# A change to a kernel

A Trainium2 kernel in Tile. Each change is traced through the code before it is run; then its result is given, and at the end why.

## The inputs

From the reference program:

~~~python
D_MODEL = 2048
BATCH = 1
SEQ = 512
DEPTH = 1
DEC_BATCH = 8
DEC_SEQ = 16
PAST_LEN = 256
CHUNK = 64
MIX_WIDTH = D_MODEL
CONV_WIDTH = MIX_WIDTH // 2
CONV_KERNEL = 31
CONV_STATE = CONV_KERNEL - 1
HG_WIDTH = MIX_WIDTH - CONV_WIDTH
HG_HEAD_DIM = 128
HG_HEADS = HG_WIDTH // HG_HEAD_DIM
HG_BLOCK = CHUNK // 4
D_FF = ((8 * D_MODEL + 767) // 768) * 256
IN_COLS = 2 * CONV_WIDTH + 4 * HG_WIDTH
SPLITS = [CONV_WIDTH, 2 * CONV_WIDTH, 2 * CONV_WIDTH + HG_WIDTH,
          2 * CONV_WIDTH + 2 * HG_WIDTH, 2 * CONV_WIDTH + 3 * HG_WIDTH]
ALPHA = (2.0 * DEPTH) ** 0.25
BETA = (8.0 * DEPTH) ** -0.25
LN_EPS = 1e-5
kernel_name = "hymba_conformer_hgrn2_stream_step"
_first_inputs = setup_inputs
_narrow_inputs = setup_inputs
~~~

The reference program's inputs, by name, type and shape:

~~~text
x_prompt: float32 [1, 512, 2048]
x_sample: float32 [8, 16, 2048]
cache_conv: float32 [1, 8, 30, 1024]
state_hgrn: float32 [1, 8, 8, 128, 128]
w_in: float32 [1, 2048, 6144]
b_in: float32 [1, 6144]
w_dw: float32 [1, 31, 1024]
b_dw: float32 [1, 1024]
conv_norm_g: float32 [1, 1024]
conv_norm_b: float32 [1, 1024]
hg_lower_bounds: float32 [2, 1024]
hg_norm_g: float32 [1, 128]
w_out: float32 [1, 2048, 2048]
ln1_g: float32 [1, 2048]
ln1_b: float32 [1, 2048]
w_gate: float32 [1, 2048, 5632]
w_up: float32 [1, 2048, 5632]
w_down: float32 [1, 5632, 2048]
ln2_g: float32 [1, 2048]
ln2_b: float32 [1, 2048]
~~~

## The kernel

This version passes the check below. Parts that the changes do not touch are left out, as marked.

~~~python
from collections import deque
from contextlib import ExitStack
import numpy as np
import concourse.bass as bass
import concourse.tile as tile
from concourse import mybir
from concourse._compat import with_exitstack
F32 = mybir.dt.float32
F32R = mybir.dt.float32r
U8 = mybir.dt.uint8
AF = mybir.ActivationFunctionType
ALU = mybir.AluOpType
AX = mybir.AxisListType
PSUM = bass.MemoryType.PSUM
P = 128
D = 2048
KD = D // P
NTOK = 640
TH = NTOK // 2
SEQ = 512
NB = 8
LB = 16
CW = 1024
CT = CW // P
TAPS = 31
HIST = TAPS - 1
HEADS = 8
DFF = 5632
FT = DFF // P
QUADS = FT // 2
PAIRS_OUT = KD // 2
DOWN = (1, 2, 6, 7, 4, 5, 3)
EARLY = 20
ALPHA = 2.0 ** 0.25
EPS = 1e-5
DEFER = 4
NORM_AT = 6
PRODUCTS = ((1, 2), (6, 7), (5, 3), (4,))
STORED = ((4,), (6, 7), (5, 3))
BUDGET = 2.5
PER_TRANSFER = 72
SHARE = 0.8
SPARE = 1.8
MIXERS = "c0 c1 h0 c2 h1 c3 c4 h2 c5 h3 c6 c7 h4 h5 h6 h7".split()
LEVELS = (2, 4, 8, 16, 32, 64)
C_BIN = 0
C_WDW = C_BIN + 48
C_BDW = C_WDW + CT * TAPS
C_CNG = C_BDW + CT
C_CNB = C_CNG + CT
C_LB = C_CNB + CT
C_NG = C_LB + 2 * HEADS
C_L1G = C_NG + 1
C_L1B = C_L1G + KD
C_L2G = C_L1B + KD
C_L2B = C_L2G + KD
NPAR = C_L2B + KD
M_ID = 0
M_ONES = M_ID + P
M_PAIRS = M_ONES + P
M_STREAM = M_PAIRS + P
NCON = M_STREAM + NB
@with_exitstack
def kernel_body(ctx, tc, xT, cacheT, s_in, w_in, w_out, w_last, w_gate, w_up, w_down,
                               params, consts, masks, yT, conv_p, hg_p, conv_s, hg_s):
    nc = tc.nc
    vec, act, pool, pe = nc.vector, nc.scalar, nc.gpsimd, nc.tensor
    cp = ctx.enter_context(tc.tile_pool(name="cp", bufs=1))
    wp = ctx.enter_context(tc.tile_pool(name="wp", bufs=3))
    xp = ctx.enter_context(tc.tile_pool(name="xp", bufs=1))
    tp = ctx.enter_context(tc.tile_pool(name="tp", bufs=4))
    sp = ctx.enter_context(tc.tile_pool(name="sp", bufs=2))
    dp = ctx.enter_context(tc.tile_pool(name="dp", bufs=1, space=bass.MemoryType.DRAM))
    psum = ExitStack()
    pg = psum.enter_context(tc.tile_pool(name="pg", bufs=2, space=PSUM))
    ph = psum.enter_context(tc.tile_pool(name="ph", bufs=2, space=PSUM))
    def psg():
        return pg.tile([P, 2, 512], F32, tag="g", name="psg")
    def psd():
        return ph.tile([P, 2, 512], F32, tag="h", name="psd")
    def psh():
        return ph.tile([P, 1024], F32, tag="h", name="psh")
    def tmp(shape=(P, NTOK)):
        return tp.tile(list(shape), F32, tag="tmp", name="tmp")
    ctx.enter_context(tc.manual_schedule(engines={mybir.EngineType.PE, mybir.EngineType.DVE, mybir.EngineType.Activation}))
    mixer = ExitStack()
    hp = mixer.enter_context(tc.tile_pool(name="hp", bufs=1))
    par = cp.tile([P, NPAR], F32, name="par")
    con = cp.tile([P, NCON], F32, name="con")
    msk = cp.tile([P, len(LEVELS), P // 2], U8, name="msk")
    def col(i):
        return par[:, i:i + 1]
    ident = con[:, M_ID:M_ID + P]
    ones = con[:, M_ONES:M_ONES + P]
    pairs = con[:, M_PAIRS:M_PAIRS + P]
    smask = con[:, M_STREAM:M_STREAM + NB]
    eps = cp.tile([P, 1], F32, name="eps")
    vec.memset(eps, EPS)
    warm = cp.tile([P, 1], F32, name="warm")
    def load_constants():
        nc.sync.dma_start(par, params)
        nc.sync.dma_start(con, consts)
        mraw = hp.tile([P, len(LEVELS), P // 2], F32, tag="s0", name="mraw")
        nc.sync.dma_start(mraw, masks)
        pool.tensor_copy(msk, mraw)
    lanes = []
    fillers = deque()
    credit = [0.0]
    def tick(budget=BUDGET):
        credit[0] = min(credit[0], 0.0) + budget
        for g in list(lanes):
            try:
                credit[0] -= next(g)
            except StopIteration:
                lanes.remove(g)
        while fillers and credit[0] > 0:
            cost = fill()
            if cost is None:
                break
            credit[0] -= cost
    def fill():
        try:
            return next(fillers[0])
        except StopIteration:
            fillers.popleft()
            return 0.0
    def finish(g):
        for _ in g:
            pass
    def part(src, hi, lo, lows=None):
        act.copy(hi, src)
        low = lambda: vec.tensor_tensor(lo, src, hi.bitcast(F32), op=ALU.subtract)
        lows.append(low) if lows is not None else low()
    def columns(w, n=4):
        hi, lo = w
        return [(hi[:, P * q:P * (q + 1)], lo[:, P * q:P * (q + 1)]) for q in range(n)]
    feed = deque()
    sources = deque()
    ready = deque()
    lows = deque()
    rings = deque([wp] * 3)
    def take(ahead=None):
        if ahead is None:
            ahead = len(rings) - 1
        while (feed or sources) and len(ready) <= ahead:
            if not sources:
                sources.append(feed.popleft()())
            src = sources.popleft()
            n = src.shape[-1]
            hi, lo = (rings[0].tile([P, 512], F32R, tag=tag, name=tag, bufs=3 if rings[0] is wp else 1)[:, :n]
                      for tag in ("hi", "lo"))
            rings.rotate(-1)
            part(src, hi, lo, lows)
            if feed:
                sources.append(feed.popleft()())
            ready.append(columns((hi, lo), n // P))
        while len(lows) > len(ready) - 1:
            lows.popleft()()
        return ready.popleft()
    def settle():
        while lows:
            lows.popleft()()
    def feed_weights(*srcs, offset=2500):
        raws = []
        def width(src):
            return src.shape[-1] * (src.shape[1] if len(src.shape) == 3 else 1)
        def raw():
            if not raws:
                with tc.high_priority(offset=offset):
                    t = wp.tile([P, 1024], F32, tag="raw", name="raw")
                    j = 0
                    for src in srcs:
                        out = t[:, j:j + width(src)]
                        if len(src.shape) == 3:
                            out = out.rearrange("p (j c) -> p j c", c=P)
                        nc.sync.dma_start(out, src)
                        j += width(src)
                raws.append(t)
            return raws[0]
        total = sum(width(src) for src in srcs)
        for j in range(0, total, 512):
            w = min(512, total - j)
            feed.append(lambda j=j, w=w: raw()[:, j:j + w])
    def split(kt, half, src, lows=None):
        t = xp.tile([P, 2, TH], F32R, tag=f"x{kt}_{half}", name="x")
        part(src, t[:, 0], t[:, 1], lows)
        return t[:, 0], t[:, 1]
    background = deque()
    since = [0]
    def mac(out, w, x, start, stop):
        since[0] += 3 * len(x)
        if since[0] >= PER_TRANSFER and background:
            since[0] = 0
            background.popleft()()
        for ps, (xh, xl) in zip(out, x):
            pe.matmul(ps, w[0], xh, start=start, stop=False)
            pe.matmul(ps, w[0], xl, start=False, stop=False)
        for ps, (xh, xl) in zip(out, x):
            pe.matmul(ps, w[1], xh, start=False, stop=stop)
    def gemm(xs, out, done, each=None):
        for u in range(4):
            ws = take()
            for q in range(4):
                kt = 4 * u + q
                mac(out, ws[q], xs[kt], kt == 0, kt == KD - 1)
            tick()
            settle()
            if u == 3:
                credit[0] -= done() or 0.0
            if each:
                each(u)
    xs = {}
    def load_x(kt):
        t = tmp()
        with tc.high_priority(offset=5000):
            nc.sync.dma_start(t, xT[:, kt])
        xs[kt] = [split(kt, h, t[:, TH * h:TH * (h + 1)]) for h in range(2)]
# ... lines 218 to 235 left out
    lbt = cp.tile([P, 5 * HEADS], F32, name="lbt")
    lm, e0, e1, lb, oml = (lbt[:, HEADS * i:HEADS * (i + 1)] for i in range(5))
    def lower_bounds():
        l0, l1 = par[:, C_LB:C_LB + HEADS], par[:, C_LB + HEADS:C_LB + 2 * HEADS]
        vec.tensor_tensor(lm, l0, l1, op=ALU.max)
        vec.tensor_tensor(e0, l0, lm, op=ALU.subtract)
        vec.tensor_tensor(e1, l1, lm, op=ALU.subtract)
        act.activation(e0, e0, AF.Exp)
        act.activation(e1, e1, AF.Exp)
        vec.tensor_tensor(e1, e0, e1, op=ALU.add)
        vec.reciprocal(e1, e1)
        vec.tensor_tensor(lb, e0, e1, op=ALU.mult)
        vec.tensor_scalar(oml, lb, -1.0, 1.0, op0=ALU.mult, op1=ALU.add)
    def log_rsqrt(dst, v):
        act.activation(dst, v, AF.Ln)
        yield 0.0
        act.activation(dst, dst, AF.Exp, scale=-0.5)
    def newton(dst, v, scr):
        vec.tensor_tensor(scr, dst, dst, op=ALU.mult)
        vec.scalar_tensor_tensor(scr, scr, -0.5, v, op0=ALU.mult, op1=ALU.mult)
        vec.scalar_tensor_tensor(dst, scr, 1.5, dst, op0=ALU.add, op1=ALU.mult)
    def both(ps):
        return ps[:, :, :TH]
    def by_half(t):
        return t.rearrange("p (h n) -> p h n", h=2)
    HALF = QUADS * P
    s_d = {i: [dp.tile([P, HALF], F32, name=f"s{i}_{p}") for p in range(PAIRS_OUT)] for i in (5, 7, 6, 3)}
    def quarter_of(p, r, c):
        return w_down[2 * p + r, :, HALF * c:HALF * (c + 1)]
    def sum_weights(out, src, accumulate):
        for j in range(2):
            o, i = (t[:, HALF // 2 * j:HALF // 2 * (j + 1)] for t in (out, src))
            if accumulate:
                background.append(lambda o=o, i=i: pool.dma_start(o, i, accum_op=ALU.add))
            else:
                background.append(lambda o=o, i=i: pool.dma_start(o, i))
    def weight_sums():
        for terms in (lambda p: [(5, quarter_of(p, 1, 0), quarter_of(p, 1, 1)),
                                 (7, quarter_of(p, 0, 0), quarter_of(p, 1, 0))],
                      lambda p: [(6, s_d[5][p], quarter_of(p, 0, 0))],
                      lambda p: [(3, s_d[6][p], quarter_of(p, 0, 1))]):
            for n in range(2):
                for p in range(PAIRS_OUT):
                    for i, *two in terms(p):
                        sum_weights(s_d[i][p], two[n], n == 1)
    mixed = {}
    def new_mixed(i):
        if i % 2 == 0:
            mixed[i // 2, "pair"] = xp.tile([P, 2, NTOK], F32, tag=f"mx{i // 2}", name="mx")
        mixed[i] = mixed[i // 2, "pair"][:, i % 2]
        return mixed[i]
    def conv_tile(c):
# ... lines 288 to 290 left out
        u = hp.tile([P, HIST + SEQ], F32, tag="u", name="u", bufs=2)
        us = hp.tile([P, NB, HIST + LB], F32, tag="us", name="us", bufs=2)
        pool.memset(u[:, :HIST], 0.0)
        hist = tmp((P, NB, HIST))
        pool.dma_start(hist, cacheT[c])
        pool.tensor_copy(us[:, :, :HIST], hist)
        def streams(ap):
            return ap.rearrange("p (b l) -> p b l", b=NB)
        def gate():
            act.activation(by_half(cv), both(pb), AF.Sigmoid, bias=col(C_BIN + CT + c))
        def glu():
            for out, a, g in ((u[:, HIST:HIST + TH], pa[:, 0, :TH], cv[:, :TH]),
                              (u[:, HIST + TH:], pa[:, 1, :SEQ - TH], cv[:, TH:SEQ]),
                              (us[:, :, HIST:], streams(pa[:, 1, SEQ - TH:TH]), streams(cv[:, SEQ:]))):
                vec.scalar_tensor_tensor(out, a, col(C_BIN + c), g, op0=ALU.add, op1=ALU.mult)
            st = tmp((P, HIST * (NB + 1)))
            pool.tensor_copy(st[:, :HIST], u[:, SEQ:])
            pool.tensor_copy(streams(st[:, HIST:]), us[:, :, LB:])
            pool.dma_start(conv_p[c], st[:, :HIST])
            pool.dma_start(conv_s[c], st[:, HIST:])
            fillers.append(conv_taps(c, u, us))
            return 1.0
        oa, ob = [pa[:, 0, :TH], pa[:, 1, :TH]], [pb[:, 0, :TH], pb[:, 1, :TH]]
        if c == 0:
            first_pair([oa, ob])
            gate()
            glu()
        else:
            gemm(xs, ob, gate)
            gemm(xs, oa, glu)
    taps_done = [0]
    def conv_taps(c, u, us):
        cv = mixed[c]
        yp, ys = cv[:, :SEQ], cv[:, SEQ:].rearrange("p (b l) -> p b l", b=NB)
        w0 = C_WDW + c * TAPS
        for j in range(TAPS):
            for y, x in ((yp, u[:, j:j + SEQ]), (ys, us[:, :, j:j + LB])):
                if j == 0:
                    vec.tensor_scalar(y, x, col(w0), col(C_BDW + c), op0=ALU.mult, op1=ALU.add)
                else:
                    vec.scalar_tensor_tensor(y, x, col(w0 + j), y, op0=ALU.mult, op1=ALU.add)
            yield 0.93
        conv_sum(c)
        taps_done[0] += 1
        yield 0.7
    csum = sp.tile([P, NTOK], F32, tag="sums", name="csum")
    def conv_sum(c):
        if c == 1:
            vec.tensor_tensor(csum, mixed[0], mixed[1], op=ALU.add)
        elif c > 1:
            vec.tensor_tensor(csum, csum, mixed[c], op=ALU.add)
    def mean_of(t, out, n):
        for i in range(0, n, TH):
            j = i // TH
            pe.matmul(out[:, 512 * j:512 * j + TH], ones, t[:, i:i + TH], start=True, stop=True)
    def conv_norm():
        yield 0.0
        mean = psh()
        mean_of(csum, mean, NTOK)
        mv, *spare = [sp.tile([P, NTOK], F32, tag=tag, name="cn") for tag in ("xr", "xr", "sums")]
        act.activation(by_half(mv), by_half_ps(mean), AF.Copy, scale=float(D // CW))
        yield 0.0
        for c in range(CT + 2):
            if c < CT:
                vec.tensor_tensor(mixed[c], mixed[c], mv, op=ALU.subtract)
            if c == 2:
                vec.tensor_copy(csum, spare[0])
            elif c > 2:
                vec.tensor_tensor(csum, csum, spare[c % 2], op=ALU.add)
            if 0 < c <= CT:
                act.activation(spare[(c - 1) % 2], mixed[c - 1], AF.Square)
            yield 1.4
        var = psh()
        mean_of(csum, var, NTOK)
        rs, (v, sc) = csum, spare
        act.activation(by_half(v), by_half_ps(var), AF.Identity, bias=eps, scale=float(D // CW))
        yield from log_rsqrt(rs, v)
        yield 0.0
        newton(rs, v, sc)
        yield 2.2
        for c in range(CT + 2):
            if c < CT:
                vec.tensor_tensor(mixed[c], mixed[c], rs, op=ALU.mult)
            if c > 1:
                vec.tensor_tensor(mixed[c - 2], mixed[c - 2], spare[c % 2], op=ALU.mult)
            if 0 < c <= CT:
                for func, out in ((AF.Sigmoid, spare[(c - 1) % 2]), (AF.Identity, mixed[c - 1])):
                    act.activation(out, mixed[c - 1], func, bias=col(C_CNB + c - 1), scale=col(C_CNG + c - 1))
            yield 1.4
    def by_half_ps(ps):
        return ps.rearrange("p (h n) -> p h n", h=2)[:, :, :TH]
    qm = hp.tile([P, NB, P], F32, name="qm")
    pool.memset(qm, 0.0)
    def silu_from(ps, dst, bias):
        sg = tmp()
        act.activation(by_half(sg), both(ps), AF.Sigmoid, bias=bias)
        vec.scalar_tensor_tensor(by_half(dst), both(ps), bias, by_half(sg), op0=ALU.add, op1=ALU.mult)
    def wide(tag):
        return sp.tile([P, NTOK], F32, tag=tag, name=tag, bufs=1)
    def blk(t, c):
        return t[:, P * c:P * (c + 1)]
    def chunks(t, n):
        return t[:, :P * n].rearrange("p (c t) -> p c t", t=P)
    def transposed(src, dst=None):
        ps = psh()
        for c in range(5):
            pe.transpose(blk(ps, c), blk(src, c), ident)
        if dst is not None:
            act.copy(dst, ps[:, :NTOK])
        return ps
    def head(h, each=None):
        nt = 2 * CT + h
        s0 = hp.tile([P, NB, P], F32, tag="s0", name="s0")
        pool.dma_start(s0, s_in[:, h].rearrange("b k v -> k b v"))
        f, k, q, late = wide("a0"), wide("a1"), wide("a2"), {}
        def out():
            ps = psg()
            return ps, [ps[:, 0, :TH], ps[:, 1, :TH]]
        def forget():
            sf = tmp()
            act.activation(by_half(sf), both(pf), AF.Sigmoid, bias=col(C_BIN + nt + HEADS))
            vec.tensor_scalar(f, sf, oml[:, h:h + 1], lb[:, h:h + 1], op0=ALU.mult, op1=ALU.add)
            vec.tensor_scalar(k, f, -1.0, 1.0, op0=ALU.mult, op1=ALU.add)
            return 0.8
        def query():
            silu_from(pq, q, col(C_BIN + nt))
            lanes.append(recurrence(h, f, k, q, s0, late))
            return 0.8
        def value():
            late["v"] = wide("a4")
            act.activation(by_half(late["v"]), both(pi), AF.Identity, bias=col(C_BIN + nt + 2 * HEADS))
        def output_gate():
            late["g"] = wide("a7")
            silu_from(pgt, late["g"], col(C_BIN + nt + 3 * HEADS))
            return 0.8
        pf, o = out()
        gemm(xs, o, forget)
        pq, o = out()
        gemm(xs, o, query)
        pi, o = out()
        gemm(xs, o, value)
        pgt, o = out()
        gemm(xs, o, output_gate, each)
    def recurrence(h, f, k, q, s0, late):
        a = wide("a3")
        def upper(t, c, m):
            return blk(t, c).rearrange("p (b two m) -> p b two m", two=2, m=m)[:, :, 1]
        ps = psh()
        for c in range(5):
            even = blk(q, c).rearrange("p (b two) -> p b two", two=2)[:, :, 0]
            pe.matmul(blk(ps, c)[:, :P // 2], blk(k, c), even, start=True, stop=True)
        fv, kv, qv = (t.rearrange("p (b two) -> p b two", two=2) for t in (f, k, q))
        vec.tensor_tensor(kv[:, :, 0:1], kv[:, :, 0:1], fv[:, :, 1:2], op=ALU.mult)
        yield -0.5
        for c in range(5):
            odd = blk(q, c).rearrange("p (b two) -> p b two", two=2)[:, :, 1]
            pe.matmul(blk(ps, c)[:, P // 2:], blk(k, c), odd, start=True, stop=True)
        by_pair = a.rearrange("p (c b two) -> p c two b", two=2, b=P // 2)
        for two in range(2):
            vec.tensor_tensor(by_pair[:, :, two], chunks(ps, 5)[:, :, P // 2 * two:P // 2 * (two + 1)],
                              pairs[:, P // 2 * two:P // 2 * (two + 1)].unsqueeze(1).to_broadcast([P, 5, P // 2]),
                              op=ALU.mult)
        tt = hp.tile([P, NTOK], F32, tag="tt", name="tt")
        t = tt[:, :NTOK // 2]
        vec.tensor_tensor(t.unsqueeze(2), fv[:, :, 0:1], fv[:, :, 1:2], op=ALU.mult)
        vec.tensor_tensor(qv[:, :, 0:1], qv[:, :, 0:1], fv[:, :, 0:1], op=ALU.mult)
        vec.tensor_tensor(qv[:, :, 1:2], qv[:, :, 1:2], t.unsqueeze(2), op=ALU.mult)
        off = NTOK // 2
        yield 0.9
        vt, kt = wide("a6"), wide("a5")
        for i, m in enumerate(LEVELS):
            if m == 16:
                transposed(late["v"], vt)
            nblk = 5 if m < LB else 4
            n = P * nblk
            ps = psh()
            for c in range(nblk):
                pe.matmul(ps[:, P // 2 * c:P // 2 * (c + 1)], blk(k, c), upper(q, c, m), start=True, stop=True)
            by_block = {"m": m, "b": P // (2 * m)}
            vec.copy_predicated(
                a[:, :n].rearrange("p (c b two m) -> p c b two m", two=2, **by_block)[:, :, :, 1],
                msk[:, i].rearrange("p (b m) -> p b m", m=m).unsqueeze(1).to_broadcast([P, nblk, P // (2 * m), m]),
                ps[:, :n // 2].rearrange("p (c b m) -> p c b m", **by_block))
            nb = n // (2 * m)
            tv = t[:, :2 * nb].rearrange("p (b two) -> p b two", two=2)
            kv = k[:, :n].rearrange("p (b two m) -> p b two m", two=2, m=m)[:, :, 0]
            qv = q[:, :n].rearrange("p (b two m) -> p b two m", two=2, m=m)[:, :, 1]
            vec.tensor_tensor(kv, kv, tv[:, :, 1:2].to_broadcast([P, nb, m]), op=ALU.mult)
            vec.tensor_tensor(qv, qv, tv[:, :, 0:1].to_broadcast([P, nb, m]), op=ALU.mult)
            t2 = tt[:, off:off + nb]
            off += nb
            vec.tensor_tensor(t2.unsqueeze(2), tv[:, :, 0:1], tv[:, :, 1:2], op=ALU.mult)
            if m == 8:
                t16 = t2
                pool.tensor_copy(stream_blocks(qm), q[:, SEQ:].rearrange("p (b l) -> p b l", b=NB))
            t = t2
            yield 0.3
        t128 = t
        vms = []
        for g in range(2):
            vm = tmp((P, 4, P))
            vec.tensor_tensor(vm, blk(vt, 4).unsqueeze(1).to_broadcast([P, 4, P]),
                               smask[:, 4 * g:4 * g + 4].unsqueeze(2).to_broadcast([P, 4, P]), op=ALU.mult)
            vms.append(vm)
        transposed(k, kt)
        yield -0.5
        pk, pks = psh(), psh()
        for c in range(4):
            pe.matmul(blk(pk, c), blk(kt, c), blk(vt, c), start=True, stop=True)
        st = hp.tile([P, 4, P], F32, tag="st", name="st")
        vec.tensor_copy(st[:, 0], blk(pk, 0))
        for c in range(1, 4):
            vec.scalar_tensor_tensor(st[:, c], st[:, c - 1], t128[:, c:c + 1], blk(pk, c),
                                     op0=ALU.mult, op1=ALU.add)
        pool.dma_start(hg_p[h], st[:, 3])
        for g in range(2):
            pe.matmul(pks[:, 512 * g:512 * (g + 1)], blk(kt, 4), vms[g], start=True, stop=True)
        yield -1.4
        po = psh()
        for c in range(5):
            pe.matmul(blk(po, c), blk(a, c), blk(vt, c), start=True, stop=c == 0)
            if 0 < c < 4:
                pe.matmul(blk(po, c), blk(q, c), st[:, c - 1], start=False, stop=True)
        for b in range(NB):
            pe.matmul(blk(po, 4), qm[:, b], s0[:, b], start=False, stop=b == NB - 1)
        for b in range(NB):
            vec.scalar_tensor_tensor(s0[:, b], s0[:, b], t16[:, 32 + b:33 + b], blk(pks, b),
                                     op0=ALU.mult, op1=ALU.add)
        pool.dma_start(hg_s[:, h].rearrange("b k v -> k b v"), s0)
        sq = tmp()
        act.activation(sq, po[:, :NTOK], AF.Square)
        yield -1.5
        sm = hp.tile([P, 3, 5], F32, tag="sm", name="sm", bufs=2)
        ms, rs, sc = sm[:, 0], sm[:, 1], sm[:, 2]
        vec.tensor_reduce(ms, chunks(sq, 5), AX.X, ALU.add)
        vec.tensor_scalar(ms, ms, 1.0 / P, EPS, op0=ALU.mult, op1=ALU.add)
        act.activation(rs, ms, AF.Sqrt)
        yield 0.8
        vec.reciprocal(rs, rs)
        newton(rs, ms, sc)
        on = tmp()
        vec.tensor_tensor(chunks(on, 5), chunks(po, 5), rs.unsqueeze(2).to_broadcast([P, 5, P]), op=ALU.mult)
        yield 1.2
        pt = transposed(on)
        mx = new_mixed(CT + h)
        vec.scalar_tensor_tensor(mx, pt[:, :NTOK], col(C_NG), late["g"], op0=ALU.mult, op1=ALU.mult)
        yield 0.3
    def stream_blocks(t):
        base = t[:, 0, :LB]
        return bass.AP(base.tensor, base.offset, [list(base.ap[0]), [P + LB, NB], [1, LB]])
    ms = {kt: [None, None] for kt in range(KD)}
    def split_mixed(kt, h):
        ms[kt][h] = split(kt, h, mixed[kt][:, TH * h:TH * (h + 1)])
    def split_early(u):
        for kt in range(4 * u, min(4 * u + 4, KD - 1)):
            split_mixed(kt, 0)
        if u == 0:
            raw = wp.tile([P, 1024], F32, tag="raw", name="raw")
            nc.sync.dma_start(raw[:, :DEFER * P], w_last)
            last_w.extend(hp.tile([P, HIST + SEQ], F32R, tag="u", name="wl", bufs=2) for _ in range(2))
            part(raw[:, :DEFER * P], *(t[:, :DEFER * P] for t in last_w))
    last_w = []
    def split_second():
        for kt in range(KD - 1):
            split_mixed(kt, 1)
            yield 0.8
# ... lines 557 to 574 left out
    for job in MIXERS[1:]:
        i = int(job[1])
        if job[0] == "h":
            if i == NORM_AT:
                while fillers:
                    fill()
                lanes.append(conv_norm())
            head(i, split_early if i == HEADS - 1 else None)
            continue
# ... lines 584 to 589 left out
    def half(t, h):
        return t[:, TH * h:TH * (h + 1)]
    def res_pair(p, h):
        return res[p][:, :, TH * h:TH * (h + 1)]
    def pair_tmp():
        return tmp((P, 2, TH))
    def accumulate(sums, t, first):
        if first:
            vec.tensor_copy(sums, t)
        else:
            vec.tensor_tensor(sums, sums, t, op=ALU.add)
    def project(h, sums):
# ... lines 602 to 604 left out
        for p in range(KD // 2):
            ps = psg()
            xr = sp.tile([P, 2, TH], F32, tag="xr", name="xr")
            pool.dma_start(xr, xT[:, 2 * p:2 * p + 2, TH * h:TH * (h + 1)])
            wait = h == 0 and 2 * p < DEFER
            for j in range(2):
# ... lines 611 to 621 left out
            if wait:
                while lanes:
                    tick(SPARE)
                split_mixed(KD - 1, 0)
# ... lines 626 to 631 left out
            for p2, ps2, xr2 in pend:
                if h == 0:
                    res[p2] = xp.tile([P, 2, NTOK], F32, tag=f"mx{p2}", name="res")
# ... lines 635 to 638 left out
    def mean_pair(sums, out):
        for j in range(2):
            pe.matmul(out, ones, sums[:, j], start=j == 0, stop=j == 1)
    def across(t):
        return t.unsqueeze(1).to_broadcast([P, 2, TH])
    h_d = [dp.tile([P, 2, NTOK], F32, name=f"h_d{p}") for p in range(KD // 2)]
    PAIRS = [0, 4, 1, 5, 2, 6, 3, 7]
    def norm1(h, sums):
# ... lines 647 to 673 left out
        def run(n=4):
            n = min(n, len(lows))
            for _ in range(n):
                lows.popleft()()
            return 0.45 * n
        def affine(p):
            r = res_pair(p, h)
            for j in range(2):
                n = 2 * p + j
                act.activation(r[:, j], r[:, j], AF.Identity, bias=col(C_L1B + n), scale=col(C_L1G + n))
                if h == 0 or n >= KD // 2:
                    hs[n][h] = split(n, h, r[:, j], lows)
            if h == 1:
                pool.dma_start(h_d[p], res[p])
        if h == 0:
            for i, p in enumerate(PAIRS):
# ... lines 690 to 715 left out
            yield run()
    def pair_sums():
        return sp.tile([P, 2, TH], F32, tag="sums", name="sums")
    for h in range(2):
        sums = pair_sums()
        project(h, sums)
        lanes.append(norm1(h, sums))
    mixer.close()
    gp = ctx.enter_context(tc.tile_pool(name="gp", bufs=5))
    rings.append(gp)
    KH = KD // 2
    b11, b21 = [hs[k][0] for k in range(KH)], [hs[KH + k][0] for k in range(KH)]
    t1, t2, t3, t4 = [], [], [], []
    def combine(k):
        lower, upper = res[k // 2][:, k % 2], res[k // 2 + KH // 2][:, k % 2]
        h11, h12, h21, h22 = half(lower, 0), half(lower, 1), half(upper, 0), half(upper, 1)
        ta, tb = pair_tmp(), pair_tmp()
        vec.tensor_tensor(ta[:, 0], h12, h11, op=ALU.subtract)
        vec.tensor_tensor(ta[:, 1], h22, ta[:, 0], op=ALU.subtract)
        vec.tensor_tensor(tb[:, 0], h22, h12, op=ALU.subtract)
        vec.tensor_tensor(tb[:, 1], ta[:, 1], h21, op=ALU.subtract)
        return ta, tb
    def combined(k, ta, tb, lows):
        m = xp.tile([P, 2, 2, TH], F32R, tag=f"mx{k // 2 + KH // 2 * (k % 2)}", name="t12")
        part(ta, m[:, 0], m[:, 1], lows)
        t1.append((m[:, 0, 0], m[:, 1, 0]))
        t2.append((m[:, 0, 1], m[:, 1, 1]))
        m = sp.tile([P, 2, TH], F32R, tag=f"a{k}", name="t3", bufs=1)
        part(tb[:, 0], m[:, 0], m[:, 1], lows)
        t3.append((m[:, 0], m[:, 1]))
        t4.append(split(k, 1, tb[:, 1], lows))
    later = deque()
    def follow(budget=SHARE):
        while later and budget > 0:
            cost, f = later.popleft()
            f()
            budget -= cost
    def product(out, x, s):
        for q, c in enumerate(take()):
            k = 4 * s + q
            mac([out], c, [x[k]], k == 0, k == KH - 1)
        settle()
        follow()
    def early(store):
        ps = psg()
        for s in range(2):
            product(ps[:, 0, :TH], b11, s)
            product(ps[:, 1, :TH], b21, s)
            if s == 0:
                tick()
        t = pair_sums()
        def first():
            act.copy(t[:, 0], ps[:, 0, :TH])
        def second():
            vec.tensor_tensor(t[:, 1], t[:, 0], ps[:, 1, :TH], op=ALU.add)
            pool.dma_start(store, t)
        later.extend([(SHARE, first), (0.4, second)])
        tick()
    def feed_quad(wq, stored):
        for s in range(2):
            a, mixes = {}, {}
            def mix(x, y, op):
                t = gp.tile([P, 512], F32, tag="S", name="S")
                vec.tensor_tensor(t, x, y, op=op)
                return t
            def raw(name, s=s, a=a):
                if not a:
                    with tc.high_priority(offset=2500):
                        for i in range(2):
                            t = wp.tile([P, 1024], F32, tag="raw", name="raw")
                            nc.sync.dma_start(t, wq[s, i])
                            a[f"1{i + 1}"], a[f"2{i + 1}"] = t[:, :512], t[:, 512:]
                return a[name]
            def s1(name, mixes=mixes, raw=raw):
                mixes[1] = mix(raw("21"), raw("22"), ALU.add)
                return raw(name)
            def s2(mixes=mixes, raw=raw):
                mixes[2] = mix(mixes[1], raw("11"), ALU.subtract)
                return mixes[2]
            forms = {
                1: lambda raw=raw: raw("11"),
                2: lambda s1=s1: s1("12"),
                6: s2,
                7: lambda raw=raw: mix(raw("11"), raw("21"), ALU.subtract),
                5: lambda mixes=mixes: mixes[1],
                3: lambda raw=raw, mixes=mixes: mix(raw("12"), mixes[2], ALU.subtract),
                4: (lambda s1=s1: s1("22")) if stored else lambda raw=raw: raw("22"),
            }
            for i in sum(STORED if stored else PRODUCTS, ()):
                feed.append(forms[i])
    banks = [psg, psd]
    def quad(stored, c11, c12, c21, c22, upper, lower):
        groups = PRODUCTS if stored is None else STORED
        bank = {}
        for group in groups:
            banks.reverse()
            ps = banks[0]()
            bank.update((i, ps[:, n, :TH]) for n, i in enumerate(group))
        operand = {1: b11, 2: b21, 3: b22, 4: t4, 5: t1, 6: t2, 7: t3}
        u, u2 = pair_sums(), pair_sums()
        p1 = u[:, 0]
        def add(out, x, i, op=ALU.add):
            return 0.4, lambda: vec.tensor_tensor(out, x, bank[i], op=op)
        sums = {
            2: [(0.0, lambda: act.copy(p1, bank[1])), add(c11, p1, 2)],
            7: [add(u[:, 1], p1, 6), add(u2[:, 0], u[:, 1], 7)],
            3: [add(c22, u2[:, 0], 5), add(u2[:, 1], u[:, 1], 5), add(c12, u2[:, 1], 3), (0.7, upper)],
        }
        sums.setdefault(4 if stored is None else 7, []).append(add(c21, u2[:, 0], 4, ALU.subtract))
        if stored is not None:
            pool.dma_start(p1, stored[:, 0])
            pool.dma_start(c11, stored[:, 1])
        for s in range(2):
            for i in sum(groups, ()):
                product(bank[i], operand[i], s)
                if s == 1:
                    later.extend(sums.get(i, []))
                    for f in after:
                        f()
        later.append((0.7, lower))
    act_d = [dp.tile([P, 2, NTOK], F32, name=f"act_d{j}") for j in range(QUADS)]
    t2_d = [dp.tile([P, 2, TH], F32, name=f"t2_d{jj}") for jj in range(QUADS // 2)]
    def swiglu(j):
        stored = early_d[2 * j:2 * j + 2] if 2 * j < EARLY else [None, None]
        g = [sp.tile([P, NTOK], F32, tag="xr", name="gu") for _ in range(2)]
        def silu(e):
            sg = tmp()
            act.activation(sg, g[e], AF.Sigmoid)
            later.append((0.7, lambda: vec.tensor_tensor(g[e], g[e], sg, op=ALU.mult)))
        quad(stored[0], half(g[0], 0), half(g[0], 1), half(g[1], 0), half(g[1], 1),
             lambda: silu(0), lambda: silu(1))
        v = [tmp() for _ in range(2)]
        def store(e):
            vec.tensor_tensor(g[e], g[e], v[e], op=ALU.mult)
            pool.dma_start(act_d[j][:, e], g[e])
        if j == QUADS - 1:
            after.append(begin)
        quad(stored[1], half(v[0], 0), half(v[0], 1), half(v[1], 0), half(v[1], 1),
             lambda: store(0), lambda: store(1))
    spaces = deque([("x", k) for k in (*range(4), *range(8, 12))] + [("a", k) for k in range(4)] +
                   [("y", k) for k in (*range(8, 12), *range(4))] + [("x", k) for k in (*range(4, 8), *range(12, 16))] +
                   [("a", k) for k in range(4, 8)] + [("y", k) for k in (*range(12, 16), *range(4, 8))])
    ops = {i: [] for i in DOWN}
    progress = [-1, 0, 0]
    def space():
        kind, k = spaces[0]
        spaces.rotate(-1)
        if kind == "a":
            return sp.tile([P, 2, TH], F32R, tag=f"a{k}", name="b", bufs=1)
        return xp.tile([P, 2, TH], F32R, tag=f"x{k}_{int(kind == 'y')}", name="b")
    def loads(i, jj):
        parts = {1: ("11",), 2: ("21",), 6: ("22", "12", "11"), 7: ("22", "12"), 4: ("t2", "21"),
                 5: ("12", "11"), 3: ("22",)}[i]
        out = []
        tags = [("tmp", "pre")[jj % 4 < 2]] if i == DOWN[0] else [("pre", "xr")[jj % 4 > 1]] if len(parts) == 1 else \
            ["pre", "xr", "tmp"]
        if i == DOWN[-1]:
            tags = ["pre"]
        for tag, name in zip(tags, parts):
            if tag == "pre":
                t = gp.tile([P, 2, TH], F32, tag="pre", name="pre", bufs=2)
            elif tag == "xr":
                t = sp.tile([P, 2, TH], F32, tag="xr", name="pre2")
            else:
                t = pair_tmp()
            if name == "t2":
                pool.dma_start(t, t2_d[jj])
            else:
                pool.dma_start(t, half3(act_d[jj + QUADS // 2 * (int(name[0]) - 1)], int(name[1]) - 1))
            out.append(t)
        return out
    def half3(t, h):
        return t[:, :, TH * h:TH * (h + 1)]
    def prepare(i):
        nth = DOWN.index(i)
        got, coming = deque(), iter(range(QUADS // 2))
        def more(n):
            while len(got) < n and (k := next(coming, None)) is not None:
                got.append(loads(i, k))
        ahead = 4 if i in (1, 2) else 2
        more(ahead)
        yield None
        for jj in range(QUADS // 2):
            more(ahead)
            t, *others = got.popleft()
            if i == 6:
                b12, b11_ = others
                vec.tensor_tensor(b12, b12, b11_, op=ALU.subtract)
                yield 0.85
            for o in others[:1]:
                vec.tensor_tensor(t, t, o, op=ALU.subtract)
                yield 0.85
            if i == 6:
                pool.dma_start(t2_d[jj], t)
            while nth and (progress[0] < nth - 1 or jj > 8 and progress[0] == nth - 1 and
                           (progress[1] < PAIRS_OUT - 1 or progress[2] < 2)):
                yield None
            hi, lo = space(), space()
            act.copy(hi, t)
            yield None
            vec.tensor_tensor(lo, t, hi.bitcast(F32), op=ALU.subtract)
            ops[i].extend((hi[:, e], lo[:, e]) for e in range(2))
            yield 0.85
    def begin():
        if not fillers:
            fillers.append(prepare(DOWN[0]))
        fill()
    def down_weights(i, p, j, n):
        w = {1: lambda: quarter_of(p, 0, 0), 2: lambda: quarter_of(p, 0, 1), 4: lambda: quarter_of(p, 1, 1)}
        return (w[i]() if i in w else s_d[i][p])[:, P * j:P * (j + n)]
    def runs(i):
        if i == DOWN[0]:
            return [(range(q, q + 4), [(j, min(4, QUADS - j)) for j in range(0, QUADS, 4)]) for q in (0, 4)]
        return [((p,), [(j, min(8, QUADS - j)) for j in range(0, QUADS, 8)]) for p in range(PAIRS_OUT)]
    def feed_down(i):
        for group, turns in runs(i):
            for j, n in turns:
                step = 2 if n == 4 else 1
                for p in group[::step]:
                    feed_weights(*(down_weights(i, p + e, j, n) for e in range(step)))
    acts = []
    early_d = []
    after = []
    for wq, stored in products:
        feed_quad(wq, stored)
    for i in DOWN:
        feed_down(i)
    for i in range(EARLY):
        early_d.append(dp.tile([P, 2, TH], F32, name=f"early{i}"))
        early(early_d[i])
    while lanes:
        tick()
    b22 = [hs[KH + k][1] for k in range(KH)]
# ... lines 949 to 951 left out
    def quarter(p, r, h):
        return res[p][:, r, TH * h:TH * (h + 1)]
    def down(i, done, between=None):
# ... lines 955 to 959 left out
        for group, turns in runs(i):
            for p in group:
                bank[p] = one_bank()
                if i == DOWN[0]:
                    res[p] = xp.tile([P, 2, NTOK], F32, tag=f"mx{p}", name="res")
                    nc.sync.dma_start(res[p], h_d[p])
            for j0, n in turns:
                for p in group:
# ... lines 968 to 981 left out
                    if j == QUADS:
                        later.extend(done(p, bank[p]))
    def one_bank():
        return pd.tile([P, 512], F32, tag="d", name="psd")[:, :TH]
    def add(out, x, i=ALU.add, cost=0.5):
        return cost, lambda: vec.tensor_tensor(out, out, x, op=i)
    def twice(x):
        return x.unsqueeze(1).to_broadcast([P, 2, TH])
    def lower(p):
        return res[p][:, 1].rearrange("p (h t) -> p h t", h=2)
    def done1(p, x):
        two = res[p].rearrange("p r (h t) -> p r h t", h=2)
        return [(0.85, lambda r=r, op=op: vec.scalar_tensor_tensor(two[:, r], two[:, r], ALPHA, twice(x),
                                                                   op0=ALU.mult, op1=op))
                for r, op in ((0, ALU.add), (1, ALU.subtract))]
    def done2(p, x):
        return [add(quarter(p, 0, 0), x)]
    def done6(p, x):
        return [add(lower(p), twice(x), cost=0.85), add(quarter(p, 0, 1), x, ALU.subtract)]
    def done7(p, x):
        return [add(lower(p), twice(x), ALU.subtract, cost=0.85)]
    sums0 = []
    def done4(p, x):
        if p == 0:
            sums0.append(pair_sums())
        return [add(quarter(p, 1, 0), x, ALU.subtract),
                (0.85, lambda: accumulate(sums0[0], res_pair(p, 0), p == 0))]
    first = []
    def done5(p, x):
        if p == 0:
            first.append(sp.tile([P, 2, TH], F32, tag="xr", name="first"))
        return [add(quarter(p, 1, 1), x), add(quarter(p, 0, 1), x, ALU.subtract),
                (0.5, lambda: accumulate(first[0][:, 0], quarter(p, 1, 1), p == 0))]
    def pivot():
        mean = one_bank()
        pe.matmul(mean, ones, first[0][:, 0], start=True, stop=True)
        m = first[0][:, 1]
        act.activation(m, mean, AF.Copy, scale=2.0)
        yield 0.0
        for p in range(PAIRS_OUT):
            r = res_pair(p, 1)
            vec.tensor_tensor(r, r, across(m), op=ALU.subtract)
            yield 0.85
# ... lines 1025 to 1055 left out
    def norm2(h, stat, sums, squares):
# ... lines 1057 to 1066 left out
        else:
            for p in (1, 4):
                centred(p, h, pool, m)
            for p in mine[:3]:
                centred(p, h, vec, m)
# ... lines 1072 to 1081 left out
        for p in (1, 4):
            normed(p, h, pool, rs)
        for i, p in enumerate(mine):
            if i + 3 < len(mine):
# ... lines 1086 to 1090 left out
    def centred(p, h, eng, m):
        r = res_pair(p, h)
        eng.tensor_tensor(r, r, across(m), op=ALU.subtract)
    def normed(p, h, eng, rs):
        r = res_pair(p, h)
        eng.tensor_tensor(r, r, across(rs), op=ALU.mult)
    def scaled(p, h, second=None):
        r = res_pair(p, h)
        for j in range(2):
            n = 2 * p + j
            g, b = col(C_L2G + n), col(C_L2B + n)
            if j and second is not None:
                second.tensor_scalar(r[:, j], r[:, j], g, b, op0=ALU.mult, op1=ALU.add)
            else:
                act.activation(r[:, j], r[:, j], AF.Identity, bias=b, scale=g)
        nc.sync.dma_start(yT[2 * p:2 * p + 2, :, TH * h:TH * (h + 1)].rearrange("n p t -> p n t"), r)
    follow(1e9)
    psum.close()
    pd = ctx.enter_context(tc.tile_pool(name="pd", bufs=8, space=PSUM))
    for i, done in zip(DOWN, (done1, done2, done6, done7, done4, done5)):
        down(i, done)
        if i == 4:
            follow(1e9)
            lanes.append(norm2_first(sums0[0]))
    follow(1e9)
    lanes.append(pivot())
    sums, squares = pair_sums(), pair_sums()
    stat = []
    def total(j, terms, start, stop):
        for i, t in enumerate(terms):
            pe.matmul(stat[0][j], ones, t, start=start and i == 0, stop=stop and i == len(terms) - 1)
    def square(out, x):
        return 0.0, lambda: act.activation(out, x, AF.Square)
    def done3(p, x):
        r = quarter(p, 0, 1)
        if p == PAIRS_OUT - 1:
            last.append((r, x))
            return []
        pair, sq = res_pair(p, 1), pair_tmp()
        return [add(r, x), square(sq, pair), (0.85, lambda: accumulate(sums, pair, p == 0)),
                (0.85, lambda: accumulate(squares, sq, p == 0))]
    last = []
    def most():
        r, sq = quarter(PAIRS_OUT - 1, 1, 1), tmp((P, TH))
        act.activation(warm, eps, AF.Ln)
        act.activation(sq, r, AF.Square)
        def sum_up():
            stat.append([one_bank(), one_bank()])
            for j, t, partial in ((0, r, sums), (1, sq, squares)):
                total(j, [partial[:, 0], partial[:, 1], t], True, False)
        return sum_up
    rest = []
    down(DOWN[-1], done3, deque([lambda: None, lambda: None, lambda: rest.append(most()),
                                 lambda: None, lambda: rest.pop()()]))
    (r, x), sq = last[0], tmp((P, TH))
    vec.tensor_tensor(r, r, x, op=ALU.add)
    act.activation(sq, r, AF.Square)
    total(0, [r], False, True)
    total(1, [sq], False, True)
    lanes.append(norm2(1, stat[0], sums, squares))
    while lanes:
        tick()
def _layout(inp):
    f = lambda a: np.ascontiguousarray(a)
    x = np.concatenate([inp["x_prompt"].reshape(SEQ, D), inp["x_sample"].reshape(NB * LB, D)], axis=0)
    def tiles(w):
        n = w.shape[1] // P
        return f(w.reshape(2, 8, P, n, P).transpose(3, 2, 0, 1, 4).reshape(n, P, 2, 1024))
    def quads(w):
        return f(w.reshape(2, 2, 4, P, QUADS, 2, P).transpose(4, 1, 0, 3, 5, 2, 6).reshape(QUADS, 2, 2, P, 1024))
    def cols(v):
        return v.reshape(-1, P).T
# ... lines 1163 to 1180 left out
    return {
        "xT": f(x.reshape(NTOK, KD, P).transpose(2, 1, 0)),
        "cacheT": f(inp["cache_conv"][0].reshape(NB, HIST, CT, P).transpose(2, 3, 0, 1)),
        "s_in": f(inp["state_hgrn"][0]),
        "w_in": tiles(inp["w_in"][0]),
        "w_out": tiles(inp["w_out"][0]),
# ... lines 1187 to 1194 left out
_OUTS = [("yT", (KD, P, NTOK)), ("conv_p", (CT, P, HIST)), ("hg_p", (HEADS, P, P)),
         ("conv_s", (CT, P, NB * HIST)), ("hg_s", (NB, HEADS, P, P))]
def kernel(**inputs):
    import concourse.bacc as bacc
# ... lines 1199 to 1201 left out
    args = [nc.dram_tensor(n, a.shape, mybir.dt.from_np(a.dtype), kind="ExternalInput").ap()
            for n, a in arrays.items()]
    args += [nc.dram_tensor("o_" + n, s, F32, kind="ExternalOutput").ap() for n, s in _OUTS]
# ... lines 1205 to 1209 left out
    return (np.ascontiguousarray(y[:SEQ]).reshape(1, SEQ, D),
            np.ascontiguousarray(y[SEQ:]).reshape(NB, LB, D),
            np.ascontiguousarray(cvp.reshape(CW, HIST).T).reshape(1, 1, HIST, CW),
            np.ascontiguousarray(hgp).reshape(1, 1, HEADS, P, P),
            np.ascontiguousarray(cvs.reshape(CW, NB, HIST).transpose(1, 2, 0)).reshape(1, NB, HIST, CW),
            np.ascontiguousarray(hgs).reshape(1, NB, HEADS, P, P))
~~~

## The check

Each version is built for the chip and then run in the instruction-level simulator with its race detector on. The run must end, and the outputs must be finite and agree with the reference within bounds. A version can fail by a data race, a semaphore race, a deadlock, NaN or inf, wrong values, a read of memory that it has not written, or a refusal by the build. The simulator fills memory that was never written with NaN and refuses most reads of bytes that still belong to an earlier tile. Tile gives a tile its slot at its first write; tiles of one tag take their slots in the order in which the code first writes them, while other ready work may be reordered; a deadlock over slots is found when the kernel is built.

## Change 1, to the kernel above

~~~diff
--- before.py
+++ after.py
@@ -82,7 +82,7 @@
         return ph.tile([P, 1024], F32, tag="h", name="psh")
     def tmp(shape=(P, NTOK)):
         return tp.tile(list(shape), F32, tag="tmp", name="tmp")
-    ctx.enter_context(tc.manual_schedule(engines={mybir.EngineType.PE, mybir.EngineType.DVE, mybir.EngineType.Activation}))
+    ctx.enter_context(tc.manual_schedule(engines={mybir.EngineType.PE, mybir.EngineType.DVE, mybir.EngineType.Activation, mybir.EngineType.Pool}))
     mixer = ExitStack()
     hp = mixer.enter_context(tc.tile_pool(name="hp", bufs=1))
     par = cp.tile([P, NPAR], F32, name="par")
@@ -400,8 +400,6 @@
         return ps
     def head(h, each=None):
         nt = 2 * CT + h
-        s0 = hp.tile([P, NB, P], F32, tag="s0", name="s0")
-        pool.dma_start(s0, s_in[:, h].rearrange("b k v -> k b v"))
         f, k, q, late = wide("a0"), wide("a1"), wide("a2"), {}
         def out():
             ps = psg()
@@ -414,7 +412,7 @@
             return 0.8
         def query():
             silu_from(pq, q, col(C_BIN + nt))
-            lanes.append(recurrence(h, f, k, q, s0, late))
+            lanes.append(recurrence(h, f, k, q, late))
             return 0.8
         def value():
             late["v"] = wide("a4")
@@ -431,7 +429,9 @@
         gemm(xs, o, value)
         pgt, o = out()
         gemm(xs, o, output_gate, each)
-    def recurrence(h, f, k, q, s0, late):
+    def recurrence(h, f, k, q, late):
+        s0 = hp.tile([P, NB, P], F32, tag="s0", name="s0")
+        pool.dma_start(s0, s_in[:, h].rearrange("b k v -> k b v"))
         a = wide("a3")
         def upper(t, c, m):
             return blk(t, c).rearrange("p (b two m) -> p b two m", two=2, m=m)[:, :, 1]
@@ -823,8 +823,8 @@
         }
         sums.setdefault(4 if stored is None else 7, []).append(add(c21, u2[:, 0], 4, ALU.subtract))
         if stored is not None:
-            pool.dma_start(p1, stored[:, 0])
-            pool.dma_start(c11, stored[:, 1])
+            for t, n in ((p1, 0), (c11, 1)):
+                later.append((0.0, lambda t=t, n=n: pool.dma_start(t, stored[:, n])))
         for s in range(2):
             for i in sum(groups, ()):
                 product(bank[i], operand[i], s)
~~~

### Trace

1. The hunks, in order.
   - `manual_schedule` gains `EngineType.Pool`: Pool compute and Pool-issued DMAs now keep code order.
   - `head` loses the `s0` tile (hp, tag `s0`, one slot) and its load.
   - `query` passes one argument fewer.
   - `recurrence` drops `s0` from its signature and creates and loads it itself.
   - In `quad`, the two loads of `p1` (tag `sums`) and `c11` (tag `xr` or `tmp`) become zero-cost entries of `later`.

2. In-order Pool can hang if a Pool instruction waits for something written later in the code. With all four engines in code order, data dependences point backwards; slot releases are the exception. So each Pool-first-written tile needs a look.

3. Does `s0` of head h+1 come before the release of head h's `s0`? `query` runs after the last `tick()` of the second gemm. Lane h takes step 1 on the next tick. Value and gate give 8 ticks, and the next head's forget and query give 8 more; the new lane's first step is tick 17 at the earliest. Steps of `recurrence`: 1 (`yield -0.5`), 2 (`yield 0.9`), 3 to 8 for six `LEVELS`, 9, 10 (`yield -1.4`), 11. Step 11 emits `pool.dma_start(hg_s[:, h]...)`, the last use. 11 is below 17, and conv tiles between heads only widen the gap.

4. Had the load stayed in `head`, head h+1's load would have come at tick 8, ahead of step 11. The move therefore matters. The earlier user `mraw` is read by `pool.tensor_copy(msk, mraw)` directly after its load; the call site of `load_constants` is left out. First reads of `s0` are step 11's matmuls, after the load of step 1.

5. Names: `h` and `s_in` are in reach of the generator, and no other printed caller passes `s0`. `late["v"]` is set after tick 4 and read at step 6; `late["g"]` is set after tick 8 and read at step 14. Both are unchanged.

6. `u` and `us` (two slots) are first written by Pool, and `conv_tile(2)` needs `conv_taps(0)` emitted before `pool.memset(u[:, :HIST], 0.0)`. The lines that might call `fill()` against `taps_done` are left out (288 to 290, 584 to 589). No printed line contradicts it.

7. `tmp` has four slots. `hist` is read by the following copy, and `st` by the following DMAs. A recurrence holds at most two (`vms`, steps 9 to 10), and two recurrences do not overlap, since step 15 ends before tick 17. Slots suffice.

8. `xr` in `project`: conv_norm's two `xr` tiles come first. Its steps number about 25 against 32 ticks of heads 6 and 7, so it is exhausted before. The draining of `pend` and the body of `norm1` are left out.

9. `quad`: can `p1` be read before its load is emitted? `later` is a FIFO popped by `follow`. The load entries go in before the products; `add(u[:, 1], p1, 6)` is appended at s == 1, so it follows. `upper`, which reads `c11`, also follows. Binding `t=t, n=n` is right, and `stored` is a parameter never rebound.

10. Do the deferred loads have their slots? The previous quad's reads of `u`, `u2`, and `store` of the previous `g`, already sit ahead in `later`, so all are emitted first. At the old place the `p1` load would have preceded them, a wait on later code. The early results are stored through the same FIFO, before, and Tile orders the DRAM read after the write; the Trainium skill says the same queue alone would not order two DMAs.

11. `prepare(1)` is primed in the last quad: loads jj 0, 1 take `pre`, jj 2, 3 take `tmp`. First-write order of `tmp` is v0, v1 of j=20, sg0, sg1 of j=21, jj2, jj3, then v0, v1 of j=21. The old v's stores leave `later` in j=21's first quad. A middle trip, jj=4, reuses jj=0's `pre` after its `lo` is emitted. For i=6, two of each of three tags are held, within 2, 2 and 4; the final stage uses only `pre`, two ahead.

12. `background` sums run in dependency order: every copy before its accumulate, and `s_d[5]` before `s_d[6]` before `s_d[3]`. `qm` copies for h+1 follow head h's matmuls. Pool touches no PSUM in the printed lines.

13. Weighing: the two loads that would have stalled an ordered Pool are exactly those moved, and counts and FIFO order close them. The riskiest new access is the `s0` load in `recurrence`, closed by the step-11 `hg_s` store before tick 17. The remaining doubt is a slot cycle through unseen lines in `project` or `conv_tile`, which would be a hang. The forecast is a pass.

Verdict before the run: it passes the check (chance of passing: 77 in 100).

### Result

The version passed the check.

## Why change 1 passed

A near version deadlocked:

~~~text
DeadlockException: Deadlock detected!
Tile res_22965 (needed by I-22966, InstDMACopy from kernel.py::965) is waiting for a slot of tag 'mx0' of pool 'xp' (bufs=1); all of that tag's slots are held by t12_11258.
Tile res_23478 (needed by I-23479, InstDMACopy from kernel.py::965) is waiting for a slot of tag 'mx4' of pool 'xp' (bufs=1); all of that tag's slots are held by t12_11300.
Tile res_22968 (needed by I-22969, InstDMACopy from kernel.py::965) is waiting for a slot of tag 'mx1' of pool 'xp' (bufs=1); all of that tag's slots are held by t12_11532.
[cut]
~~~

From that version to this one:

~~~diff
--- before.py
+++ after.py
@@ -824,6 +824,6 @@
         sums.setdefault(4 if stored is None else 7, []).append(add(c21, u2[:, 0], 4, ALU.subtract))
         if stored is not None:
-            pool.dma_start(p1, stored[:, 0])
-            pool.dma_start(c11, stored[:, 1])
+            for t, n in ((p1, 0), (c11, 1)):
+                later.append((0.0, lambda t=t, n=n: pool.dma_start(t, stored[:, n])))
         for s in range(2):
             for i in sum(groups, ()):
~~~

The riskiest place is `c11` of the gate quad: `g[0]` has tag `xr`, two slots, both held by the previous `g` pair. Each slot is freed only after `pool.dma_start(act_d[j][:, e], g[e])`.

At the end of a stored quad, `later` still holds five entries: three adds, `upper` and `lower`, because `product` calls `follow()` before `later.extend(sums.get(i, []))`. After the second quad, `upper` and `lower` are `store(0)` and `store(1)`.

The near version called `pool.dma_start(c11, stored[:, 1])` at once. With Pool in code order, that load stood before the stores that free its slot: a cycle from `swiglu(1)` on. Now `later.append((0.0, lambda t=t, n=n: pool.dma_start(t, stored[:, n])))` queues it behind both stores.

The near run's printed waits are probably downstream: `res` tiles, loaded by `nc.sync.dma_start(res[p], h_d[p])`, wait for `t12` slots that the stalled products still hold. The `xr` wait is not among the printed lines. The deciding rule is code order on Pool together with slot release after the last access, taken from the code and the stated slot behaviour. The deadlock was found while building.

On a chip. No chip run of this version is shown, and a pass in the simulator leaves that open.

The trace in hindsight. The forecast was right. Step 10 decided it: "`store` of the previous `g`" sits ahead in `later`. It stressed the `p1` load, whose `sums` slot, after the first stored quad, waits on printed vector adds only; the cycle closes through `c11`.

Step 13 is false in "The two loads that would have stalled an ordered Pool are exactly those moved": three are moved (`s0`, `p1`, `c11`), and on the printed lines `s0` and `c11` close cycles. An unmoved `s0` load under an ordered Pool was not run here.

The recounts hold: the next lane starts at tick 17, `hg_s` is stored at step 11, and `conv_norm` takes 25 yields against 32 ticks.

Steps 4, 6 and 8 rested partly on left-out lines; the pass settles their slot doubts for this build and its simulator run only.

To carry over. When an engine is put into code order, check for each of its loads that first writes a reused slot whether the slot's previous tile is freed by an instruction of that same engine still waiting in a deferred queue; if so, queuing the load behind it removes the cycle, as here.
